# A change to a kernel

A Trainium2 kernel in Tile. Each change is traced through the code before it is run; then its result is given, and at the end why.

## The inputs

From the reference program:

~~~python
D_MODEL = 1024
BATCH = 1
SEQ = 512
DEPTH = 2
HEAD_DIM = 128
N_MEM_TOK = 256
MEM_HEADS = 4
MEM_W = MEM_HEADS * HEAD_DIM
A_GROUPS = ((128, 1), (512, 4), (2048, 16))
N_A_GROUPS = len(A_GROUPS)
A_HEADS = 8
A_W = A_HEADS * HEAD_DIM
B_Q_HEADS = 8
B_KV_HEADS = 2
B_GROUP = B_Q_HEADS // B_KV_HEADS
B_W = B_Q_HEADS * HEAD_DIM
B_KV_W = B_KV_HEADS * HEAD_DIM
MIX_W = A_W
BRANCH_W = MIX_W + MEM_W
IN_A = 3 * N_A_GROUPS * A_W + MEM_W + BRANCH_W
IN_B = B_W + 2 * B_KV_W + MEM_W + BRANCH_W
ROPE_THETA = 500000.0
ROT_DIM_A = HEAD_DIM // 4
AXIAL_THETA = 10000.0
GRID_W = 64
Q_BLOCK = 128
EPS = 1e-6
N_A = (DEPTH + 1) // 2
N_B = DEPTH // 2
kernel_name = 'hybrid_dilated_axial_gqa_encoder'
_drawn_inputs = setup_inputs
def setup_inputs(seed: int = 0) -> dict:
    key = jax.random.key(seed)
    ks = jax.random.split(key, 16)
    nrm = jax.random.normal
    f32 = jnp.float32
    return {
        'x': nrm(ks[0], (BATCH, SEQ, D_MODEL), f32),
        'mem': nrm(ks[1], (BATCH, N_MEM_TOK, D_MODEL), f32),
        'norm_g': 1.0 + 0.01 * nrm(ks[2], (DEPTH, D_MODEL), f32),
        'mem_norm_g': 1.0 + 0.01 * nrm(ks[3], (DEPTH, D_MODEL), f32),
        'w_mem_kv': nrm(ks[4], (DEPTH, D_MODEL, 2 * MEM_W), f32) * D_MODEL ** -0.5,
        'mem_qn_g': 1.0 + 0.01 * nrm(ks[5], (DEPTH, HEAD_DIM), f32),
        'mem_kn_g': 1.0 + 0.01 * nrm(ks[6], (DEPTH, HEAD_DIM), f32),
        'w_out': nrm(ks[7], (DEPTH, BRANCH_W, D_MODEL), f32) * BRANCH_W ** -0.5,
        'w_in_a': nrm(ks[8], (N_A, D_MODEL, IN_A), f32) * D_MODEL ** -0.5,
        'qn_a': 1.0 + 0.01 * nrm(ks[9], (N_A, N_A_GROUPS, HEAD_DIM), f32),
        'kn_a': 1.0 + 0.01 * nrm(ks[10], (N_A, N_A_GROUPS, HEAD_DIM), f32),
        'w_in_b': nrm(ks[11], (N_B, D_MODEL, IN_B), f32) * D_MODEL ** -0.5,
        'qn_b': 1.0 + 0.01 * nrm(ks[12], (N_B, HEAD_DIM), f32),
        'kn_b': 1.0 + 0.01 * nrm(ks[13], (N_B, HEAD_DIM), f32),
    }
def setup_inputs(seed=0):
    import zlib
    import numpy as np
    out = dict(_drawn_inputs(seed))
    spreads = {}
    factors = {'norm_g': 8.0,
     'mem_norm_g': 8.0,
     'mem_qn_g': 8.0,
     'mem_kn_g': 8.0,
     'qn_a': 8.0,
     'kn_a': 8.0,
     'qn_b': 8.0,
     'kn_b': 8.0}
    for name, (base, spread) in spreads.items():
        noise = np.random.default_rng([zlib.crc32(name.encode()), seed]).standard_normal(out[name].shape)
        drawn = base * np.exp(spread * noise) if base else spread * noise
        out[name] = __import__('jax').numpy.asarray(drawn.astype(out[name].dtype))
    for name, factor in factors.items():
        out[name] = (out[name] * factor).astype(out[name].dtype)
    return out
~~~

## The kernel

This version passes the check below. Parts that the changes do not touch are left out, as marked.

~~~python
import math
from contextlib import ExitStack
import numpy as np
import concourse.bass as bass
import concourse.tile as tile
from concourse import mybir
from concourse._compat import with_exitstack
F32 = mybir.dt.float32
F32R = mybir.dt.float32r
AF = mybir.ActivationFunctionType
ALU = mybir.AluOpType
AX = mybir.AxisListType
PSUM = bass.MemoryType.PSUM
DRAM = bass.MemoryType.DRAM
D, S, NM = 1024, 512, 256
# ... lines 16 to 32 stand in the diff
        except StopIteration:
            q.remove(t)
    def tick(self, bulk=None):
        self.slot += 1
        for t in list(self.urgent):
            if t[0] <= self.slot:
                self._step(self.urgent, t)
        n = bulk or BULK
        for t in self.bulk[:ACTIVE]:
# ... lines 42 to 47 stand in the diff
@with_exitstack
def trunk_kernel(ctx: ExitStack, tc: tile.TileContext, x, mem, wall, norm_g, mem_norm_g, gcol,
                 qn_a, kn_a, qn_b, kn_b, ident_d, mask_d, tab_a, tab_b, out):
    nc = tc.nc
    V, A, G, T = nc.vector, nc.scalar, nc.gpsimd, nc.tensor
    pool = ctx.enter_context(tc.tile_pool(name="pool", bufs=1))
    small = ctx.enter_context(tc.tile_pool(name="small", bufs=6))
    psum = ctx.enter_context(tc.tile_pool(name="psum", bufs=4, space=PSUM))
    dram = ctx.enter_context(tc.tile_pool(name="dram", bufs=4, space=DRAM))
    ctx.enter_context(tc.manual_schedule())
    drv = Driver()
    def big(dt=F32, name="big"):
# ... lines 60 to 67 stand in the diff
        return psum.tile([128, 512], F32, tag="at", name=name, bufs=4)
    def sm(n, name):
        return small.tile([128, n], F32, tag="sm%d" % n, name=name)
    def split(hi, lo, src, act=True):
        if act:
            A.copy(hi, src)
        else:
            V.tensor_copy(hi, src)
        V.tensor_tensor(lo, src, hi.bitcast(F32), ALU.subtract)
    def mm3(o, lh, ll, rh, rl, start, stop):
        T.matmul(o, lh, rh, start=start, stop=False, skip_group_check=True)
# ... lines 79 to 85 stand in the diff
        if i < n_pieces:
            count["dma"] += 1
# ... lines 88 to 102 stand in the diff
        r = []
        for _ in range(2):
            wh, wo = ready.pop(0)
            r += [(wh[:, k], wo[:, k]) for k in range(2)]
# ... lines 107 to 112 stand in the diff
                if pre:
                    pre(u, b)
# ... lines 115 to 127 stand in the diff
        e = sm(n, "mse")
        G.tensor_scalar(e, ss, EPS, None, ALU.add)
        G.tensor_tensor(r, e, half[:, 0:n], ALU.pow)
        return r
# ... lines 132 to 165 stand in the diff
        def group(w, u, b, p):
            for k in range(4):
                kk = 4 * u + k
                mm3(p, sels[b](act, 0, kk), sels[b](act, 1, kk), w[k][0], w[k][1], kk == 0, kk == 7)
        chunk(2, len(sels), group, evac, pre)
    def proj_e(act, evac):
        def group(w, u, b, p):
# ... lines 173 to 179 stand in the diff
        for j in range(n):
            jk = small.tile([128, 128], F32, tag="junk", name="junk", bufs=2)
            A.activation(jk, p[:, j * 128:(j + 1) * 128], AF.Square, scale=QS, accum_out=ss[:, j:j + 1])
        return rstd_of(ss, n)
    def head_mul(p, r, n=4):
        xn = s2(name="xn").rearrange("p (a b) -> p a b", a=4)
        V.tensor_tensor(xn[:, 0:n], p.rearrange("p (a b) -> p a b", a=4)[:, 0:n],
                        r[:, 0:n, None].to_broadcast([128, n, 128]), ALU.mult)
        return xn
    def transpose4(xn, n=4):
        p = at("qT")
        for j in range(n):
            T.transpose(p[:, j * 128:(j + 1) * 128], xn[:, j, :], ident)
        return p.rearrange("p (a b) -> p a b", a=4)
    gq_m = [gc[:, 6 + i:7 + i] for i in range(2)]
# ... lines 195 to 216 stand in the diff
            yield 1
            xn = head_mul(p, r)
# ... lines 219 to 232 stand in the diff
    def mem_q(layer, pre=None):
        qh = big(F32R, "qmh").rearrange("p (h t) -> p h t", h=4)
# ... lines 235 to 291 stand in the diff
            t = big(F32R, "y").rearrange("p (h a t) -> p h a t", h=2, a=2)
            yt += [(t[:, i, 0], t[:, i, 1]) for i in range(2)]
        def ev(b, p):
            t = s2(name="th")
            A.activation(t, p, AF.Tanh, scale=0.5)
            yield 1
            V.scalar_tensor_tensor(t, t, 1.0, p, ALU.add, ALU.mult)
            while len(os) <= first + b:
# ... lines 300 to 306 stand in the diff
        for n in range(2):
            def group(w, u, b, p):
                cs = slice(b * 128, (b + 1) * 128)
                while any(ys[4 * u + k] is None for k in range(4)):
                    drv.tick()
                for k in range(4):
                    kk = 4 * u + k
                    mm3(p, ys[kk][0][:, cs], ys[kk][1][:, cs], w[k][0], w[k][1], kk == 0, kk == 11)
# ... lines 315 to 332 stand in the diff
    nc.sync.dma_start(mask, mask_d)
    nc.sync.dma_start(tabA, tab_a.rearrange("p (a b c d) -> p a b c d", a=2, b=2, c=4))
# ... lines 335 to 358 stand in the diff
                n1(3)
                n2(2)
            if b == 1:
                n3(2)
                n2(3)
            if b == 2:
                n3(3)
    def setup():
        V.tensor_scalar(gc[:, 0:3], gc[:, 0:3], QS, None, ALU.mult)
        V.tensor_scalar(gc[:, 6:8], gc[:, 6:8], QS, None, ALU.mult)
        V.memset(gc[0:32, 0:6], 1.0)
        V.tensor_scalar(grA[:, 0], grA[:, 0], QS, None, ALU.mult)
        yield 1
        for g in range(3):
            for qk in range(2):
                for cs_ in range(2):
                    G.tensor_tensor(ropeA[:, g, qk, cs_], tabA[:, min(g, 1), cs_],
                                    grA[:, qk, g, None, :].to_broadcast([128, 4, 32]), ALU.mult)
# ... lines 377 to 388 stand in the diff
    km, vm = mem_kv(0, M)
    om, oa = [], []
    drv.later(mem_attn(qmh, qml, km, vm, om), 3)
    def qk_chunk(g):
        t = big(name="qkT").rearrange("p (h t) -> p h t", h=4)
        def ev(b, p):
# ... lines 395 to 397 left out
            ta = small.tile([128, 4, 32], F32, tag="ta", name="ta", bufs=2)
            tb_ = small.tile([128, 4, 32], F32, tag="tb", name="tb", bufs=2)
            for i, (rt, cs_) in enumerate(((ta, 0), (tb_, 1))):
                for qk in range(2):
                    hs = slice(2 * qk, 2 * qk + 2)
                    G.tensor_tensor(rt[:, hs], xn[:, hs, 0:32],
                                    ropeA[:, g, qk, cs_, b, None, :].to_broadcast([128, 2, 32]), ALU.mult)
            yield 1
            V.tensor_tensor(xn[:, :, 0:16], ta[:, :, 0:16], tb_[:, :, 16:32], ALU.subtract)
            V.tensor_tensor(xn[:, :, 16:32], ta[:, :, 16:32], tb_[:, :, 0:16], ALU.add)
# ... lines 408 to 415 stand in the diff
        t = big(name="v").rearrange("p (b e) -> p b e", b=4)
        def ev(b, p):
# ... lines 418 to 426 stand in the diff
    def attn_a(qk, vs, hv):
        st = small.tile([128, 2, 2, 2, 4], F32, tag="st", name="st", bufs=2)
        prob = []
        todo = []
        def exps():
            for dst, o, j, b, c0, c1 in todo:
                A.activation(dst[:, b, c0:c1], dst[:, b, c0:c1], AF.Exp, bias=st[:, o, j, 0, b:b + 1],
                             scale=-1.0, accum_out=st[:, o, j, 1, b:b + 1])
            todo.clear()
        for j in range(2):
            pt = big(name="p").rearrange("p (o b k) -> p o b k", o=2, b=4)
            prob.append(pt)
            G.memset(pt[:, 0, 0, 0:64], 0.0)
            G.memset(pt[:, 0, 3, 192:256], 0.0)
            for o in range(2):
                dst = pt[:, o]
# ... lines 443 to 448 stand in the diff
                        if o == 0:
                            lo, hi = max(0, 128 * b - 64), min(S, 128 * b + 192)
                            c0 = lo - (128 * b - 64)
                            c1 = c0 + hi - lo
                            T.matmul(sp[:, i, c0:c1], qk[0][:, j, qs], qk[0][:, 2 + j, lo:hi],
                                     start=True, stop=True, skip_group_check=True)
                        else:
                            c0, c1 = 0, 256
# ... lines 457 to 465 stand in the diff
        exps()
        yield 1
        ds = dram.tile([S, 2, 4], F32, name="ds")
        nat_v = ds.rearrange("(b p) o s -> p b o s", b=4)
        str_v = ds.rearrange("(p b) o s -> p b o s", b=4)
        stp = small.tile([128, 2, 4, 4], F32, tag="stp", name="stp", bufs=2)
        oth = small.tile([128, 2, 4, 4], F32, tag="oth", name="oth", bufs=2)
        V.tensor_copy(stp, st.rearrange("p o j s b -> p o b (j s)"))
# ... lines 474 to 482 left out
        nm = sm(16, "nmM")
        V.tensor_tensor(nm, own[:, :, 0], oth_[:, :, 0], ALU.min)
        d = small.tile([128, 2, 16], F32, tag="d", name="d", bufs=2)
        V.tensor_tensor(d[:, 0], nm, own[:, :, 0], ALU.subtract)
        V.tensor_tensor(d[:, 1], nm, oth_[:, :, 0], ALU.subtract)
        e = small.tile([128, 2, 16], F32, tag="e", name="e", bufs=2)
        A.activation(e, d, AF.Exp)
        yield 1
        w = small.tile([128, 2, 16], F32, tag="w", name="w", bufs=2)
        V.tensor_tensor(w[:, 0], e[:, 0], own[:, :, 1], ALU.mult)
        V.tensor_tensor(w[:, 1], e[:, 1], oth_[:, :, 1], ALU.mult)
        dn = sm(16, "dn")
        V.tensor_tensor(dn, w[:, 0], w[:, 1], ALU.add)
        rd = sm(16, "rd")
        V.reciprocal(rd, dn)
        c = small.tile([128, 2, 4, 2], F32, tag="c", name="c", bufs=2)
        V.tensor_tensor(c.rearrange("p o b j -> p (o b j)"), e[:, 0], rd, ALU.mult)
        while len(vs) < 3:
# ... lines 501 to 503 left out
        pts, rs = {}, [osum("oa"), osum("oa")]
        for i in range(len(items) + 2):
            if i < len(items):
                j, o = items[i]
                pp = prob[j][:, o]
                for b in range(4):
                    c0, c1 = (64 if o == 0 and b == 0 else 0), (192 if o == 0 and b == 3 else 256)
                    V.tensor_scalar(pp[:, b, c0:c1], pp[:, b, c0:c1], c[:, o, b, j:j + 1], None, ALU.mult)
            if i >= 2:
                j, o = items[i - 2]
                hs = slice((hv + j) * 128, (hv + j + 1) * 128)
                oo = at("oo")
                for b in range(4):
                    cs = slice(b * 128, (b + 1) * 128)
# ... lines 518 to 528 stand in the diff
                pts[j, o] = []
                for k in range(2):
                    pt = at("pt")
# ... lines 532 to 541 stand in the diff
        vs = []
        for pr in range(2):
            qk = [qk_chunk(g) for g in range(3)]
            drv.later(attn_a(qk, vs, 2 * pr), 4)
            if pr == 0:
                for g in range(3):
                    vs.append(v_chunk(g))
    ys = [None] * 12
    gate_chunk(om, 0, ys, 0)
# ... lines 551 to 560 stand in the diff
    def load_x(src):
        def ld(i):
            n, b = divmod(i, 4)
            xr[i] = s2(name="xr")
            nc.sync.dma_start(xr[i], src[b * 128:(b + 1) * 128, n * 512:(n + 1) * 512])
        return ld
    ldx = load_x(x)
    def ev_o(n, b, p):
        i = 4 * n + b
        if i == 0:
            ldx(0)
            ldx(1)
# ... lines 573 to 593 stand in the diff
    qmh, qml = mem_q(1)
    om, ob = [], []
    drv.later(mem_attn(qmh, qml, km, vm, om), 3)
    ropeB = big(name="ropeB").rearrange("p (q c b e) -> p q c b e", q=2, c=2, b=4)
    tb_raw = s2(name="tbraw").rearrange("p (c b e) -> p c b e", c=2, b=4)
    nc.sync.dma_start(tb_raw, tab_b.rearrange("p (c b e) -> p c b e", c=2, b=4))
    grB = s2(name="grB")[:, 0:256].rearrange("p (a e) -> p a e", a=2)
    nc.sync.dma_start(grB[:, 0], qn_b.to_broadcast([128, 128]))
    nc.sync.dma_start(grB[:, 1], kn_b.to_broadcast([128, 128]))
    def setup_b():
        V.tensor_scalar(grB[:, 0], grB[:, 0], QS, None, ALU.mult)
        for qk in range(2):
            for cs_ in range(2):
                G.tensor_tensor(ropeB[:, qk, cs_].rearrange("p b (h e) -> p b h e", h=2),
                                tb_raw[:, cs_, :, None, :].to_broadcast([128, 4, 2, 64]),
                                grB[:, qk].rearrange("p (h e) -> p h e", h=2)[:, None].to_broadcast([128, 4, 2, 64]), ALU.mult)
        yield 1
    drv.spawn(setup_b(), 2)
    def rope_b(xn, n, qk, b):
        ta = s2(name="ta").rearrange("p (a b) -> p a b", a=4)
        sb = s2(name="sb").rearrange("p (a b) -> p a b", a=4)
        V.tensor_tensor(ta[:, 0:n], xn[:, 0:n], ropeB[:, qk, 0, b, None, :].to_broadcast([128, n, 128]), ALU.mult)
        G.tensor_tensor(sb[:, 0:n], xn[:, 0:n], ropeB[:, qk, 1, b, None, :].to_broadcast([128, n, 128]), ALU.mult)
        yield 1
        V.tensor_tensor(xn[:, 0:n, 0:64], ta[:, 0:n, 0:64], sb[:, 0:n, 64:128], ALU.subtract)
        V.tensor_tensor(xn[:, 0:n, 64:128], ta[:, 0:n, 64:128], sb[:, 0:n, 0:64], ALU.add)
# ... lines 620 to 677 stand in the diff
        def ev_q(b, p, qh=qh, ql=ql):
            r = head_sq(p)
            yield 1
            xn = head_mul(p, r)
# ... lines 682 to 688 stand in the diff
    gate_chunk(ob, 0, ys, 4)
    gate_chunk(ob, 4, ys, 8)
    gate_chunk(om, 0, ys, 0)
    ldx = load_x(x1d)
    def ev_o2(n, b, p):
        i = 4 * n + b
        if i == 0:
            ldx(0)
            ldx(1)
            yield 1
        if i + 2 < 8:
            ldx(i + 2)
        V.tensor_tensor(xr[i], p, xr[i], ALU.add)
        nc.scalar.dma_start(out[b * 128:(b + 1) * 128, n * 512:(n + 1) * 512], xr[i])
        yield 1
    out_proj(ys, ev_o2)
    drv.drain()
def _pieces(w):
    k = w.shape[0]
    return w.reshape(k // 256, 2, 128, 512).transpose(0, 2, 1, 3).reshape(k // 256, 128, 1024)
def _weights(w_in_a, w_in_b, w_mem_kv, w_out):
    wa, wb = w_in_a[0], w_in_b[0]
    out = []
    def cols(w, *starts, n=512):
        out.append(_pieces(np.concatenate([w[:, s:s + n] for s in starts], axis=1)))
    def w_o(w):
        for c in range(2):
            p = w[:, c * 512:(c + 1) * 512]
            out.append(_pieces(np.concatenate([p[1024:], p[:1024]], axis=0)))
# ... lines 718 to 720 left out
    for hf in range(2):
        for pr in range(2):
            for g in range(3):
                q0 = g * 1024 + (4 * hf + 2 * pr) * 128
                cols(wa, q0, 3072 + q0, n=256)
            if pr == 0:
# ... lines 727 to 729 left out
        cols(wa, s)
    w_o(w_out[0])
    cols(w_mem_kv[1], 0)
    cols(w_mem_kv[1], 512)
    cols(wb, 1536)
    cols(wb, 1024)
    cols(wb, 0)
    cols(wb, 512)
    for s in (2048, 2048 + 512, 2048 + 1024):
        cols(wb, s)
    w_o(w_out[1])
    return np.ascontiguousarray(np.concatenate(out, axis=0))
def _constants():
    def inv(dim, theta):
        e = -np.arange(0, dim, 2, dtype=np.float32) / np.float32(dim)
        return (np.float64(theta) ** e.astype(np.float64)).astype(np.float32)
    pos = np.arange(S)
    ang = pos.astype(np.float32)[:, None] * inv(32, 500000.0)[None, :]
    tok = np.stack([np.arange(S).reshape(4, 128).T, np.arange(S).reshape(128, 4)], axis=1)
    a = ang[tok].astype(np.float64)
    tab_a = np.stack([np.cos(a), np.sin(a)], axis=2)
    tab_a = np.concatenate([tab_a, tab_a], axis=-1).astype(np.float32).reshape(128, 512)
    iv = inv(64, 10000.0)
    angb = np.concatenate([(pos // 64).astype(np.float32)[:, None] * iv, (pos % 64).astype(np.float32)[:, None] * iv], axis=1)
    b = angb[tok[:, 0]].astype(np.float64)
    tab_b = np.stack([np.cos(b), np.sin(b)], axis=1).astype(np.float32).reshape(128, 512)
# ... lines 756 to 759 left out
    ok_s = np.concatenate([np.abs(p - k) <= 64, (p - k) % 4 == 0], axis=1)
    mask = np.where(np.concatenate([ok_l, ok_s], axis=1), 0.0, -1e30).astype(np.float32)
    return np.eye(128, dtype=np.float32), mask, tab_a, tab_b
def _arrays(inputs):
    f = {k: np.asarray(v) for k, v in inputs.items()}
    ident, mask, tab_a, tab_b = _constants()
    gcol = np.stack([f["qn_a"][0, 0], f["qn_a"][0, 1], f["qn_a"][0, 2], f["kn_a"][0, 0], f["kn_a"][0, 1], f["kn_a"][0, 2],
                     f["mem_qn_g"][0], f["mem_qn_g"][1], f["mem_kn_g"][0], f["mem_kn_g"][1]], axis=1)
    return {
        "x": f["x"][0], "mem": f["mem"][0],
        "wall": _weights(f["w_in_a"], f["w_in_b"], f["w_mem_kv"], f["w_out"]),
        "norm_g": f["norm_g"], "mem_norm_g": f["mem_norm_g"], "gcol": np.ascontiguousarray(gcol),
        "qn_a": f["qn_a"], "kn_a": f["kn_a"], "qn_b": f["qn_b"], "kn_b": f["kn_b"],
        "ident": ident, "mask": mask, "tab_a": tab_a, "tab_b": tab_b,
    }
# ... lines 775 to 781 stand in the diff
        arrays[f"in_{name}_dram"] = a
        args.append(nc.dram_tensor(f"in_{name}_dram", a.shape, mybir.dt.from_np(a.dtype), kind="ExternalInput").ap())
    args.append(nc.dram_tensor("out_0_dram", (S, D), F32, kind="ExternalOutput").ap())
    with tile.TileContext(nc) as tc:
        trunk_kernel(tc, *args)
    r = _run(nc, [arrays], core_ids=[0])
    return r.results[0]["out_0_dram"].reshape(1, S, D)
~~~

## The check

Each version is built for the chip and then run in the instruction-level simulator with its race detector on. The run must end, and the outputs must be finite and agree with the reference within bounds. A version can fail by a data race, a semaphore race, a deadlock, NaN or inf, wrong values, a read of memory that it has not written, or a refusal by the build. The simulator fills memory that was never written with NaN and refuses most reads of bytes that still belong to an earlier tile. Tile gives a tile its slot at its first write; tiles of one tag take their slots in the order in which the code first writes them, while other ready work may be reordered; a deadlock over slots is found when the kernel is built.

## Change 1, to the kernel above

~~~diff
--- before.py
+++ after.py
@@ -16,17 +16,20 @@
 EPS = 1e-6
 QS = 128 ** -0.5
 TCKW = {}
-NBIG, NS2, NWL = 14, 9, 3
+NBIG, NS2, NWL, SCRATCH = 10, 10, 3, 4096
 BULK, ACTIVE = 2, 1
 class Driver:
     def __init__(self):
         self.slot = 0
         self.urgent = []
         self.bulk = []
+        self.after = []
     def spawn(self, gen, delay=0):
         self.urgent.append([self.slot + delay, gen])
     def later(self, gen, delay=0):
         self.bulk.append([self.slot + delay, gen])
+    def late(self, f):
+        self.after.append(f)
     def _step(self, q, t):
         try:
             t[0] = self.slot + max(1, next(t[1]))
@@ -42,6 +45,9 @@
             if n and t[0] <= self.slot:
                 self._step(self.bulk, t)
                 n -= 1
+        for f in self.after:
+            f()
+        self.after = []
     def drain(self):
         while self.urgent or self.bulk:
             self.tick(ACTIVE)
@@ -60,8 +66,8 @@
         return pool.tile([128, 2048], dt, tag="big", name=name, bufs=NBIG)
     def s2(dt=F32, name="s2"):
         return pool.tile([128, 512], dt, tag="s2", name=name, bufs=NS2)
-    def osum(name):
-        return pool.tile([128, S], F32, tag="osum", name=name, bufs=12)
+    def osum(name, dt=F32):
+        return pool.tile([128, S], dt, tag="osum", name=name, bufs=12)
     def pj(name="pj"):
         return psum.tile([128, 512], F32, tag="pj", name=name, bufs=4)
     def at(name="at"):
@@ -79,7 +85,7 @@
         T.matmul(o, lh, rl, start=False, stop=False, skip_group_check=True)
         T.matmul(o, ll, rh, start=False, stop=stop, skip_group_check=True)
     n_pieces = wall.shape[0]
-    landed, ready = [], []
+    landed, half_split, ready = [], [], []
     count = {"dma": 0, "split": 0}
     def w_dma():
         i = count["dma"]
@@ -88,15 +94,18 @@
             wl = pool.tile([128, 1024], F32, tag="wl", name="wl", bufs=NWL)
             nc.sync.dma_start(wl, wall[i])
             landed.append(wl)
-    def w_split():
+    def w_hi():
         if count["split"] < n_pieces:
             count["split"] += 1
             wl = landed.pop(0)
             wh = pool.tile([128, 2, 512], F32R, tag="wh", name="wh", bufs=4)
             wo = pool.tile([128, 2, 512], F32R, tag="wo", name="wo", bufs=4)
-            fl = wh.rearrange("p a b -> p (a b)")
-            A.copy(fl, wl)
-            V.tensor_tensor(wo.rearrange("p a b -> p (a b)"), wl, fl.bitcast(F32), ALU.subtract)
+            A.copy(wh.rearrange("p a b -> p (a b)"), wl)
+            half_split.append((wl, wh, wo))
+    def w_lo():
+        if half_split:
+            wl, wh, wo = half_split.pop(0)
+            V.tensor_tensor(wo.rearrange("p a b -> p (a b)"), wl, wh.rearrange("p a b -> p (a b)").bitcast(F32), ALU.subtract)
             ready.append((wh, wo))
             w_dma()
     def w_unit():
@@ -107,6 +116,7 @@
         return r
     def chunk(units, nb, group, evac, pre=None):
         ps = [None] * nb
+        steps = {4: [[w_hi], [w_hi, w_lo], [w_lo], []], 2: [[w_hi, w_hi, w_lo], [w_lo]]}
         for u in range(units):
             w = w_unit()
             for b in range(nb):
@@ -115,13 +125,10 @@
                 if u == 0:
                     ps[b] = pj()
                 group(w, u, b, ps[b])
-                if nb == 4:
-                    if b in (0, 1):
-                        w_split()
-                else:
-                    w_split()
+                for f in steps[nb][b]:
+                    f()
                 if u == units - 1:
-                    drv.spawn(evac(b, ps[b]), 1)
+                    drv.spawn(evac(b, ps[b]), 2)
                 drv.tick()
     def rstd_of(ss, n):
         r = sm(n, "rstd")
@@ -132,34 +139,41 @@
     ident = pool.tile([128, 128], F32, name="ident")
     mask = pool.tile([128, 512], F32, name="mask")
     gc = pool.tile([128, 10], F32, name="gc")
+    ropeA = pool.tile([128, 3, 2, 2, 4, 32], F32, name="ropeA")
     half = pool.tile([128, 8], F32, name="half")
     V.memset(half, -0.5)
     class Act:
-        def __init__(self, n, name):
-            per = 2048 // n
-            self.tiles = [[big(F32R, name).rearrange("p (k t) -> p k t", t=n) for _ in range(8 // per)] for _ in range(2)]
-            self.part = [[t[:, k] for t in ts for k in range(per)] for ts in self.tiles]
-            self.per = per
+        def __init__(self, tiles):
+            self.tiles = tiles
+            self.part = [[t[:, k] for t in ts for k in range(t.shape[1])] for ts in tiles]
         def block(self, part, j, cs):
-            k = 4 * j
-            return self.tiles[part][k // self.per][:, k % self.per:k % self.per + 4, cs]
+            ts = self.tiles[part]
+            per = ts[0].shape[1]
+            return ts[4 * j // per][:, 4 * j % per:4 * j % per + 4, cs]
+    def act_x():
+        return Act([[pool.tile([128, 4, S + 64], F32R, tag="h", name="h", bufs=4) for _ in range(2)] for _ in range(2)])
+    def act_m():
+        return Act([[big(F32R, "mT").rearrange("p (k t) -> p k t", k=8)] for _ in range(2)])
     def norm_1(xb):
-        ss = sm(1, "ss")
-        xg = big(name="xg")[:, 0:1024]
-        A.activation(xg, xb, AF.Square, scale=1.0 / 32.0, accum_out=ss)
-        return xg, rstd_of(ss, 1)
-    def norm_2(xb, xg, r, row):
-        V.scalar_tensor_tensor(xg, xb, r, row, ALU.mult, ALU.mult)
-    def norm_3(xg, dst, c0, j):
+        ss = sm(2, "ss")
+        for j in range(2):
+            A.activation(at("sq"), xb[j], AF.Square, scale=1.0 / 32.0, accum_out=ss[:, j:j + 1])
+        r, e = sm(1, "rstd"), sm(1, "mse")
+        G.tensor_tensor(e, ss[:, 0:1], ss[:, 1:2], ALU.add)
+        return rstd_of(e, 1)
+    def norm_2(xb, r, row):
+        for j in range(2):
+            V.scalar_tensor_tensor(xb[j], xb[j], r, row[:, j * 512:(j + 1) * 512], ALU.mult, ALU.mult)
+    def norm_3(xb, dst, c0, j):
         p = at("xT")
         for k in range(4):
-            T.transpose(p[:, k * 128:(k + 1) * 128], xg[:, (4 * j + k) * 128:(4 * j + k + 1) * 128], ident)
+            T.transpose(p[:, k * 128:(k + 1) * 128], xb[j][:, k * 128:(k + 1) * 128], ident)
         cs = slice(c0, c0 + 128)
         split(dst.block(0, j, cs), dst.block(1, j, cs), p.rearrange("p (k t) -> p k t", k=4))
     def nat(b):
         return lambda act, p, k: act.part[p][k][:, b * 128:(b + 1) * 128]
     def strided(c):
-        return lambda act, p, k: act.part[p][k].rearrange("p (a c) -> p a c", c=4)[:, :, c]
+        return lambda act, p, k: act.part[p][k][:, 0:S].rearrange("p (a c) -> p a c", c=4)[:, :, c]
     NAT = [nat(b) for b in range(4)]
     STR = [strided(b) for b in range(4)]
     def proj_t(act, sels, evac, pre=None):
@@ -173,7 +187,7 @@
             cs = slice(b * 128, (b + 1) * 128)
             for k in range(4):
                 kk = 4 * u + k
-                mm3(p, w[k][0][:, cs], w[k][1][:, cs], act.part[0][kk], act.part[1][kk], kk == 0, kk == 7)
+                mm3(p, w[k][0][:, cs], w[k][1][:, cs], act.part[0][kk][:, 0:S], act.part[1][kk][:, 0:S], kk == 0, kk == 7)
         chunk(2, 4, group, evac)
     def head_sq(p, n=4):
         ss = sm(n, "hss")
@@ -195,22 +209,20 @@
     gk_m = [gc[:, 8 + i:9 + i] for i in range(2)]
     def mem_norm(M, row, layer):
         nc.sync.dma_start(row, mem_norm_g[layer:layer + 1, :].to_broadcast([128, D]))
-        t = big(name="m").rearrange("p (b d) -> p b d", b=2)
-        for b in range(2):
-            nc.sync.dma_start(t[:, b], mem[b * 128:(b + 1) * 128, :])
-        yield 3
-        n = [norm_1(t[:, b]) for b in range(2)]
-        yield 1
-        for b in range(2):
-            norm_2(t[:, b], *n[b], row)
-        yield 1
+        t = [[osum("m") for _ in range(2)] for _ in range(2)]
         for b in range(2):
             for j in range(2):
-                norm_3(n[b][0], M, b * 128, j)
-            yield 1
-    def scaled_split(hi, lo, q, g):
-        A.activation(hi, q, AF.Copy, scale=g)
-        V.scalar_tensor_tensor(lo, q, g, hi.bitcast(F32), ALU.mult, ALU.subtract)
+                nc.sync.dma_start(t[b][j], mem[b * 128:(b + 1) * 128, j * 512:(j + 1) * 512])
+        yield 3
+        n = [norm_1(t[b]) for b in range(2)]
+        yield 1
+        for b in range(2):
+            norm_2(t[b], n[b], row)
+        yield 1
+        for b in range(2):
+            for j in range(2):
+                norm_3(t[b], M, b * 128, j)
+            yield 1
     def ev_norm_t(dst, gain):
         def ev(b, p):
             r = head_sq(p)
@@ -219,14 +231,17 @@
             yield 1
             q = transpose4(xn)
             cs = slice(b * 128, (b + 1) * 128)
-            scaled_split(dst[0][:, :, cs], dst[1][:, :, cs], q, gain)
+            drv.late(lambda: A.activation(dst[0][:, :, cs], q, AF.Copy, scale=gain))
+            yield 1
+            V.scalar_tensor_tensor(dst[1][:, :, cs], q, gain, dst[0][:, :, cs].bitcast(F32), ALU.mult, ALU.subtract)
         return ev
     def mem_kv(layer, M):
         kt_ = big(F32R, "kmT").rearrange("p (a h t) -> p a h t", a=2, h=4)
         vt_ = big(F32R, "vm").rearrange("p (a b e) -> p a b e", a=2, b=2)
         def ev_v(b, p):
-            split(vt_[:, 0, b], vt_[:, 1, b], p)
-            yield 1
+            A.copy(vt_[:, 0, b], p)
+            yield 1
+            V.tensor_tensor(vt_[:, 1, b], p, vt_[:, 0, b].bitcast(F32), ALU.subtract)
         proj_t(M, NAT[:2], ev_norm_t((kt_[:, 0], kt_[:, 1]), gk_m[layer]))
         proj_t(M, NAT[:2], ev_v)
         return kt_, vt_
@@ -235,57 +250,66 @@
         ql = big(F32R, "qml").rearrange("p (h t) -> p h t", h=4)
         proj_t(H, NAT, ev_norm_t((qh, ql), gq_m[layer]), pre)
         return qh, ql
-    def pipeline(n, stages):
-        for t in range(n + len(stages) - 1):
-            for k in reversed(range(len(stages))):
+    def pipeline(n, *stages):
+        last = max(k for k, _, _ in stages)
+        for t in range(n + last):
+            for k, f, late in stages:
                 if 0 <= t - k < n:
-                    stages[k](t - k)
+                    if late:
+                        drv.late(lambda f=f, i=t - k: f(i))
+                    else:
+                        f(t - k)
             yield 1
     def mem_attn(qh, ql, km, vm, res):
-        pr, pts = {}, {}
-        def s0(i):
+        sc, pr, pts, tp, oo = {}, {}, {}, {}, {}
+        def score(i):
             h, b2 = divmod(i, 2)
-            sp = at("sm").rearrange("p (b k) -> p b k", b=2)
-            nm, den = sm(2, "nmm"), sm(2, "denm")
+            sp = sc[i] = at("sm").rearrange("p (b k) -> p b k", b=2)
             for j in range(2):
                 cs = slice((2 * b2 + j) * 128, (2 * b2 + j + 1) * 128)
                 mm3(sp[:, j, :], qh[:, h, cs], ql[:, h, cs], km[:, 0, h, :], km[:, 1, h, :], True, True)
-            V.tensor_reduce(nm, sp, axis=AX.X, op=ALU.max, negate=True)
-            pp = s2(name="pm").rearrange("p (b k) -> p b k", b=2)
+        def top(i):
+            pr[i] = (sm(2, "nmm"), sm(2, "denm"), s2(name="pm").rearrange("p (b k) -> p b k", b=2))
+            V.tensor_reduce(pr[i][0], sc[i], axis=AX.X, op=ALU.max, negate=True)
+        def exps(i):
+            nm, den, pp = pr[i]
+            sp = sc.pop(i)
             for j in range(2):
                 A.activation(pp[:, j], sp[:, j], AF.Exp, bias=nm[:, j:j + 1], accum_out=den[:, j:j + 1])
-            pr[i] = pp, den
-        def s1(i):
-            pp, den = pr[i]
+        def scale(i):
+            _, den, pp = pr[i]
             rd = sm(2, "rdm")
             V.reciprocal(rd, den)
             for j in range(2):
                 V.tensor_scalar(pp[:, j], pp[:, j], rd[:, j:j + 1], None, ALU.mult)
-        def s2_(i):
-            h, b2 = divmod(i, 2)
-            pp = pr.pop(i)[0]
-            if b2 == 0:
-                pts[h] = [[s2(F32R, "pmT") for _ in range(2)] for _ in range(2)]
-            pt = at("pmt").rearrange("p (k q) -> p k q", k=2)
+        def turn(i):
+            pp = pr.pop(i)[2]
+            pts[i] = [osum("pmT", F32R).rearrange("p (k q) -> p k q", k=2) for _ in range(2)]
+            pt = tp[i] = at("pmt").rearrange("p (k q) -> p k q", k=2)
             for k in range(2):
                 for j in range(2):
                     T.transpose(pt[:, k, j * 128:(j + 1) * 128], pp[:, j, k * 128:(k + 1) * 128], ident)
-            for k in range(2):
-                cs = slice(b2 * 256, b2 * 256 + 256)
-                split(pts[h][k][0][:, cs], pts[h][k][1][:, cs], pt[:, k, :])
-        def s3(i):
+        def hi(i):
+            A.copy(pts[i][0], tp[i])
+        def lo(i):
+            V.tensor_tensor(pts[i][1], tp.pop(i), pts[i][0].bitcast(F32), ALU.subtract)
+        def pv(i):
             h, b2 = divmod(i, 2)
+            p = pts.pop(i)
             if b2 == 0:
-                return
-            p = pts.pop(h)
-            o = at("om")
+                oo[h] = at("om")
             for k in range(2):
                 hs = slice(h * 128, (h + 1) * 128)
-                mm3(o, vm[:, 0, k, hs], vm[:, 1, k, hs], p[k][0], p[k][1], k == 0, k == 1)
-            os = osum("om")
-            A.copy(os, o)
-            res.append(os)
-        yield from pipeline(8, [s0, s1, s2_, s3])
+                mm3(oo[h][:, b2 * 256:b2 * 256 + 256], vm[:, 0, k, hs], vm[:, 1, k, hs], p[0][:, k], p[1][:, k],
+                    k == 0, k == 1)
+        def out_(i):
+            h, b2 = divmod(i, 2)
+            if b2:
+                os = osum("om")
+                A.copy(os, oo.pop(h))
+                res.append(os)
+        yield from pipeline(8, (0, score, 0), (5, pv, 0), (3, turn, 0), (4, lo, 0), (2, scale, 0), (1, exps, 0),
+                            (0, top, 1), (3, hi, 1), (5, out_, 1))
     def gate_chunk(os, first, ys, at_):
         yt = []
         for _ in range(2):
@@ -300,7 +324,9 @@
                 yield 1
             V.scalar_tensor_tensor(t, t, 0.5, os[first + b], ALU.mult, ALU.mult)
             yield 1
-            split(yt[b][0], yt[b][1], t)
+            A.copy(yt[b][0], t)
+            yield 1
+            V.tensor_tensor(yt[b][1], t, yt[b][0].bitcast(F32), ALU.subtract)
             ys[at_ + b] = yt[b]
         proj_e(H, ev)
     def out_proj(ys, evac):
@@ -315,18 +341,17 @@
             chunk(3, 4, group, lambda b, p, n=n: evac(n, b, p))
     xt = []
     rows = big(name="nrow").rearrange("p (b d) -> p b d", b=2)
-    for t2 in range(2):
-        t = big(name="x").rearrange("p (b d) -> p b d", b=2)
-        for i in range(2):
-            tb = 2 * t2 + i
-            nc.sync.dma_start(t[:, i], x[tb * 128:(tb + 1) * 128, :])
-            if tb == 0:
-                nc.scalar.dma_start(rows[:, 0], norm_g[0:1, :].to_broadcast([128, D]))
-                nc.scalar.dma_start(ident, ident_d)
-            if tb == 1:
-                w_dma()
-                w_dma()
-            xt.append(t[:, i])
+    for tb in range(4):
+        t = [osum("x") for _ in range(2)]
+        for j in range(2):
+            nc.sync.dma_start(t[j], x[tb * 128:(tb + 1) * 128, j * 512:(j + 1) * 512])
+        if tb == 0:
+            nc.scalar.dma_start(rows[:, 0], norm_g[0:1, :].to_broadcast([128, D]))
+            nc.scalar.dma_start(ident, ident_d)
+        if tb == 1:
+            w_dma()
+            w_dma()
+        xt.append(t)
     tabA = s2(name="tabA").rearrange("p (a b c d) -> p a b c d", a=2, b=2, c=4)
     grA = s2(name="grA")[:, 0:192].rearrange("p (a b c) -> p a b c", a=2, b=3)
     nc.sync.dma_start(gc, gcol)
@@ -335,24 +360,26 @@
     nc.sync.dma_start(grA[:, 0], qn_a[0:1, :, 0:32].to_broadcast([128, 3, 32]))
     nc.sync.dma_start(grA[:, 1], kn_a[0:1, :, 0:32].to_broadcast([128, 3, 32]))
     w_dma()
-    H = Act(S, "h")
+    H = act_x()
     nst = {}
     def n1(tb):
         nst[tb] = norm_1(xt[tb])
     def n2(tb):
-        norm_2(xt[tb], *nst[tb], rows[:, 0])
+        norm_2(xt[tb], nst[tb], rows[:, 0])
     def n3(tb):
         for j in range(2):
-            norm_3(nst[tb][0], H, tb * 128, j)
+            norm_3(xt[tb], H, tb * 128, j)
     n1(0)
     n1(1)
     n2(0)
     n3(0)
-    w_split()
+    w_hi()
+    w_lo()
     n1(2)
     n2(1)
     n3(1)
-    w_split()
+    w_hi()
+    w_lo()
     def pre(u, b):
         if u == 0:
             if b == 0:
@@ -377,12 +404,9 @@
             yield 1
         for p in range(2):
             for j in range(2):
-                V.tensor_copy(vw[:, p, 4 * j:4 * j + 4, 0:64], H.block(p, j, slice(448, 512)).bitcast(F32))
-                V.tensor_copy(vw[:, p, 4 * j:4 * j + 4, 64:128], H.block(p, j, slice(0, 64)).bitcast(F32))
-            yield 1
-    ropeA = big(name="ropeA")[:, 0:1536].rearrange("p (g q c b e) -> p g q c b e", g=3, q=2, c=2, b=4)
-    vw = big(F32R, "vw").rearrange("p (a k t) -> p a k t", a=2, k=8)
-    M = Act(NM, "mT")
+                V.tensor_copy(H.block(p, j, slice(S, S + 64)), H.block(p, j, slice(0, 64)).bitcast(F32))
+            yield 1
+    M = act_m()
     drv.spawn(mem_norm(M, rows[:, 1], 0), 1)
     drv.spawn(setup(), 4)
     qmh, qml = mem_q(0, pre)
@@ -408,8 +432,8 @@
             yield 1
             q = transpose4(xn)
             cs = slice(b * 128, (b + 1) * 128)
-            A.activation(t[:, 0:2, cs], q[:, 0:2], AF.Copy, scale=gc[:, g:g + 1])
-            V.tensor_scalar(t[:, 2:4, cs], q[:, 2:4], gc[:, 3 + g:4 + g], None, ALU.mult)
+            drv.late(lambda: A.activation(t[:, 0:2, cs], q[:, 0:2], AF.Copy, scale=gc[:, g:g + 1]))
+            drv.late(lambda: V.tensor_scalar(t[:, 2:4, cs], q[:, 2:4], gc[:, 3 + g:4 + g], None, ALU.mult))
         proj_t(H, NAT if g == 0 else STR, ev)
         return t
     def v_chunk(g):
@@ -418,9 +442,8 @@
             A.copy(t[:, b], p)
             yield 1
         def sel(b):
-            if b:
-                return lambda act, p, k: act.part[p][k][:, 128 * b - 64:128 * b + 64]
-            return lambda act, p, k: vw[:, p, k]
+            c0 = (128 * b - 64) % S
+            return lambda act, p, k: act.part[p][k][:, c0:c0 + 128]
         proj_t(H, [sel(b) for b in range(4)] if g == 0 else STR, ev)
         return t
     MB = 3.0e38
@@ -443,6 +466,7 @@
                 new = []
                 for b2 in range(2):
                     sp = at("sa").rearrange("p (b k) -> p b k", b=2)
+                    mine = []
                     for i in range(2):
                         b = 2 * b2 + i
                         qs = slice(b * 128, (b + 1) * 128)
@@ -457,9 +481,13 @@
                             for gg in range(2):
                                 T.matmul(sp[:, i, gg * 128:(gg + 1) * 128], qk[1 + gg][:, j, qs],
                                          qk[1 + gg][:, 2 + j, qs], start=True, stop=True, skip_group_check=True)
-                        V.tensor_tensor_reduce(dst[:, b, c0:c1], sp[:, i, c0:c1], mask[:, o * 256 + c0:o * 256 + c1],
-                                               -1.0, MB, ALU.add, ALU.min, st[:, o, j, 0, b:b + 1])
-                        new.append((dst, o, j, b, c0, c1))
+                        mine.append((dst, o, j, b, c0, c1))
+                    def top(mine=mine, sp=sp, dst=dst, o=o, j=j):
+                        for i, (_, _, _, b, c0, c1) in enumerate(mine):
+                            V.tensor_tensor_reduce(dst[:, b, c0:c1], sp[:, i, c0:c1], mask[:, o * 256 + c0:o * 256 + c1],
+                                                   -1.0, MB, ALU.add, ALU.min, st[:, o, j, 0, b:b + 1])
+                    drv.late(top)
+                    new += mine
                 exps()
                 todo += new
                 yield 1
@@ -518,11 +546,13 @@
                     for k in range(2):
                         lhs = vs[0][:, (b + k) % 4, hs] if o == 0 else vs[1 + k][:, b, hs]
                         T.matmul(oo[:, cs], lhs, pts[j, o][k][:, cs], start=(k == 0), stop=(k == 1), skip_group_check=True)
-                if o:
-                    A.copy(rs[j].rearrange("p (a b) -> p a b", b=4), oo.rearrange("p (b a) -> p a b", b=4))
-                else:
-                    V.tensor_tensor(rs[j], oo, rs[j], ALU.add)
-                    oa.append(rs[j])
+                def comb(j=j, o=o, oo=oo):
+                    if o:
+                        A.copy(rs[j].rearrange("p (a b) -> p a b", b=4), oo.rearrange("p (b a) -> p a b", b=4))
+                    else:
+                        V.tensor_tensor(rs[j], oo, rs[j], ALU.add)
+                        oa.append(rs[j])
+                drv.late(comb)
             if 1 <= i <= len(items):
                 j, o = items[i - 1]
                 pp = prob[j][:, o]
@@ -532,10 +562,7 @@
                     for b in range(4):
                         T.transpose(pt[:, b * 128:(b + 1) * 128], pp[:, b, k * 128:(k + 1) * 128], ident)
                     r = s2(name="pT")
-                    if k == 0:
-                        A.copy(r, pt)
-                    else:
-                        V.tensor_copy(r, pt)
+                    drv.late(lambda r=r, pt=pt, k=k: A.copy(r, pt) if k == 0 else V.tensor_copy(r, pt))
                     pts[j, o].append(r)
             yield 1
     for hf in range(2):
@@ -551,10 +578,7 @@
     gate_chunk(oa, 0, ys, 4)
     gate_chunk(oa, 4, ys, 8)
     x1d = dram.tile([S, D], F32, name="x1d", bufs=1)
-    x1 = []
-    for _ in range(2):
-        t = big(name="x1").rearrange("p (b d) -> p b d", b=2)
-        x1 += [t[:, 0], t[:, 1]]
+    x1 = [[None, None] for _ in range(4)]
     rows = big(name="nrow").rearrange("p (b d) -> p b d", b=2)
     nc.sync.dma_start(rows[:, 0], norm_g[1:2, :].to_broadcast([128, D]))
     xr = {}
@@ -573,21 +597,20 @@
             yield 1
         if i + 2 < 8:
             ldx(i + 2)
-        cs = slice(n * 512, (n + 1) * 512)
-        V.tensor_tensor(x1[b][:, cs], p, xr[i], ALU.add)
-        nc.sync.dma_start(x1d[b * 128:(b + 1) * 128, cs], x1[b][:, cs])
+        x1[b][n] = osum("x1")
+        V.tensor_tensor(x1[b][n], p, xr[i], ALU.add)
+        yield 1
+        nc.sync.dma_start(x1d[b * 128:(b + 1) * 128, n * 512:(n + 1) * 512], x1[b][n])
         if n:
-            xg, r = norm_1(x1[b])
-            yield 1
-            norm_2(x1[b], xg, r, rows[:, 0])
+            r = norm_1(x1[b])
+            yield 1
+            norm_2(x1[b], r, rows[:, 0])
             yield 1
             for j in range(2):
-                norm_3(xg, H2, b * 128, j)
-        else:
-            yield 1
-    M = Act(NM, "mT")
+                norm_3(x1[b], H2, b * 128, j)
+    M = act_m()
     drv.spawn(mem_norm(M, rows[:, 1], 1), 8)
-    H2 = Act(S, "h")
+    H2 = act_x()
     out_proj(ys, ev_o)
     H = H2
     km, vm = mem_kv(1, M)
@@ -620,58 +643,72 @@
         yield 1
     kbT = big(F32R, "kbT").rearrange("p (a h t) -> p a h t", a=2, h=2)
     vb = big(F32R, "vb").rearrange("p (a b e) -> p a b e", a=2, b=4)
+    def late_split(hi, lo, src):
+        drv.late(lambda: A.copy(hi, src))
+        yield 1
+        V.tensor_tensor(lo, src, hi.bitcast(F32), ALU.subtract)
     def ev_kv(b, p):
         r = head_sq(p, 2)
-        split(vb[:, 0, b], vb[:, 1, b], p[:, 256:512])
+        A.copy(vb[:, 0, b], p[:, 256:512])
         yield 1
         xn = head_mul(p, r, 2)
+        V.tensor_tensor(vb[:, 1, b], p[:, 256:512], vb[:, 0, b].bitcast(F32), ALU.subtract)
         yield from rope_b(xn, 2, 1, b)
         q = transpose4(xn, 2)
         cs = slice(b * 128, (b + 1) * 128)
-        split(kbT[:, 0, :, cs], kbT[:, 1, :, cs], q[:, 0:2])
+        yield from late_split(kbT[:, 0, :, cs], kbT[:, 1, :, cs], q[:, 0:2])
     proj_t(H, NAT, ev_kv)
     def attn_b(qh, ql, kvh):
-        pr, pts, rs = {}, {}, {}
-        def s0(i):
+        sc, pr, pts, tp, rs, oo = {}, {}, {}, {}, {}, {}
+        def score(i):
             h, b = divmod(i, 4)
             cs = slice(b * 128, (b + 1) * 128)
-            sp = at("sb")
-            mm3(sp, qh[:, h, cs], ql[:, h, cs], kbT[:, 0, kvh], kbT[:, 1, kvh], True, True)
-            nm, den = sm(1, "nmb"), sm(1, "denb")
-            V.tensor_reduce(nm, sp, axis=AX.X, op=ALU.max, negate=True)
-            pp = s2(name="pb")
-            A.activation(pp, sp, AF.Exp, bias=nm, accum_out=den)
-            pr[i] = pp, den
-        def s1(i):
-            pp, den = pr[i]
+            sc[i] = at("sb")
+            mm3(sc[i], qh[:, h, cs], ql[:, h, cs], kbT[:, 0, kvh], kbT[:, 1, kvh], True, True)
+        def top(i):
+            pr[i] = sm(1, "nmb"), sm(1, "denb"), s2(name="pb")
+            V.tensor_reduce(pr[i][0], sc[i], axis=AX.X, op=ALU.max, negate=True)
+        def exps(i):
+            nm, den, pp = pr[i]
+            A.activation(pp, sc.pop(i), AF.Exp, bias=nm, accum_out=den)
+        def scale(i):
+            _, den, pp = pr[i]
             rd = sm(1, "rdb")
             V.reciprocal(rd, den)
             V.tensor_scalar(pp, pp, rd, None, ALU.mult)
-        def s2_(i):
+        def turn(i):
             b2, j = divmod(i, 2)
-            pp = pr.pop(i)[0]
+            pp = pr.pop(i)[2]
             if j == 0:
                 pts[b2] = big(F32R, "pbT").rearrange("p (a k q) -> p a k q", a=2, k=4)
-            pt = at("ptb").rearrange("p (k q) -> p k q", k=4)
+            tp[i] = at("ptb").rearrange("p (k q) -> p k q", k=4)
             for k in range(4):
-                T.transpose(pt[:, k, :], pp[:, k * 128:(k + 1) * 128], ident)
+                T.transpose(tp[i][:, k, :], pp[:, k * 128:(k + 1) * 128], ident)
+        def hi(i):
+            b2, j = divmod(i, 2)
+            A.copy(pts[b2][:, 0, :, j * 128:(j + 1) * 128], tp[i])
+        def lo(i):
+            b2, j = divmod(i, 2)
             qs = slice(j * 128, (j + 1) * 128)
-            split(pts[b2][:, 0, :, qs], pts[b2][:, 1, :, qs], pt)
-        def s3(i):
+            V.tensor_tensor(pts[b2][:, 1, :, qs], tp.pop(i), pts[b2][:, 0, :, qs].bitcast(F32), ALU.subtract)
+        def pv(i):
             h, b = divmod(i, 4)
-            if b % 2 == 0:
-                return
-            pT = pts.pop(i // 2)
+            if b % 2:
+                pT = pts.pop(i // 2)
+                o = oo[i] = at("ob")[:, 0:256]
+                es = slice(kvh * 128, (kvh + 1) * 128)
+                for k in range(4):
+                    mm3(o, vb[:, 0, k, es], vb[:, 1, k, es], pT[:, 0, k], pT[:, 1, k], k == 0, k == 3)
+        def out_(i):
+            h, b = divmod(i, 4)
             if b == 1:
                 rs[h] = osum("ob")
-            o = at("ob")[:, 0:256]
-            es = slice(kvh * 128, (kvh + 1) * 128)
-            for k in range(4):
-                mm3(o, vb[:, 0, k, es], vb[:, 1, k, es], pT[:, 0, k], pT[:, 1, k], k == 0, k == 3)
-            A.copy(rs[h][:, (b - 1) * 128:(b + 1) * 128], o)
+            if b % 2:
+                A.copy(rs[h][:, (b - 1) * 128:(b + 1) * 128], oo.pop(i))
             if b == 3:
                 ob.append(rs[h])
-        yield from pipeline(16, [s0, s1, s2_, s3])
+        yield from pipeline(16, (0, score, 0), (3, turn, 0), (5, pv, 0), (4, lo, 0), (2, scale, 0), (1, exps, 0),
+                            (0, top, 1), (3, hi, 1), (5, out_, 1))
     for kvh in range(2):
         qh = big(F32R, "qbh").rearrange("p (h t) -> p h t", h=4)
         ql = big(F32R, "qbl").rearrange("p (h t) -> p h t", h=4)
@@ -682,7 +719,7 @@
             yield from rope_b(xn, 4, 0, b)
             q = transpose4(xn)
             cs = slice(b * 128, (b + 1) * 128)
-            split(qh[:, :, cs], ql[:, :, cs], q)
+            yield from late_split(qh[:, :, cs], ql[:, :, cs], q)
         proj_t(H, NAT, ev_q)
         drv.later(attn_b(qh, ql, kvh), 5)
     ys = [None] * 12
@@ -775,7 +812,7 @@
 def kernel(**inputs):
     import concourse.bacc as _bacc
     from concourse.bass_utils import run_bass_kernel_spmd as _run
-    nc = _bacc.Bacc("TRN2", target_bir_lowering=False, num_devices=1)
+    nc = _bacc.Bacc("TRN2", target_bir_lowering=False, num_devices=1, dynamic_dma_scratch_size=SCRATCH)
     arrays, args = {}, []
     for name, a in _arrays(inputs).items():
         a = np.ascontiguousarray(a)
~~~

### Trace

1. The diff, in order.
- Constants: `NBIG` 14 to 10, `NS2` 9 to 10, new `SCRATCH` 4096. `Driver.late` queues closures that run at the end of the same `tick`.
- `osum` takes a dtype. `w_split` becomes `w_hi` and `w_lo` through `half_split`; the evac delay becomes 2.
- `ropeA` gets its own tile. H moves to tag `h` (4 buffers of 4 x 576 floats, 64 wrap columns replacing `vw`). M is two `big` tiles.
- `norm_1` squares into PSUM `at("sq")`; x, m and x1 use `osum` halves.
- `ev_norm_t`, `ev_v`, the gate, `ev_kv` and `ev_q` split hi and lo over two ticks.
- `mem_attn` and `attn_b` become six-deep pipelines, and `attn_a` defers its readers.
- `Bacc` gets `dynamic_dma_scratch_size=SCRATCH`.

2. Does SBUF still fit? Bytes per partition: `big` 114688 to 81920 (-32768), `s2` +2048, `h` 4 x 9216 = +36864, `ropeA` 1536 floats = +6144. The net is +12288. The scratch falls from the 16 KiB that the Trainium skill's SBUF page gives to 4096, also 12288. The margin is the one the passing version had. The printed DMAs are issued from sync and scalar, and that page ties the carveout to SWDGE, so the smaller scratch has no printed user.

3. Weights. `steps[4]` per unit is hi; hi, lo; lo; none. That gives two hi and two lo, FIFO through `half_split`, and `ready` gains two. `steps[2]` runs hi, hi, lo, then lo: also two. The startup pair primes `ready`. `wh` has 4 buffers: two in use, two being filled. Closed.

4. Wrap columns. `sel(0)` has c0 = (0-64) % 512 = 448 and reads 448:576. `setup` writes 512:576 from 0:64, the bytes `vw` held. `proj_e` slices `0:S`, and `strided` slices `0:S`. `setup` starts by slot 4, long before `v_chunk(0)`. `M.block(part, 1, cs)` has per = 8, so index 0, rows 4:8. Correct.

5. `norm_1`: each half is scaled by 1/32 before the square, and the two sums are added on GpSimd from SBUF. `r` there is never written and never read; `rstd_of` creates its own. ScalarE may write fp32 PSUM. Values agree.

6. Are late closures bound to the right objects? `pipeline` binds `f` and `i`; `top`, `comb` and the copy lambda bind by default arguments. `ev_norm_t` uses generator locals and runs before the next slot. `exps` in `attn_a` uses `todo` from the previous tick, after its `top`. Closed.

7. PSUM groups: `oo[h]` in `mem_attn` holds columns 0:256 and 256:512. The first half is completed (k = 0, 1) before the second half's start clears the bank's bits, so no partial sum is overwritten. The same holds for `oo` in `attn_a`, block by block.

8. Do 10 `big` slots suffice in the first layer? In the steady phase `v` is 3, `p` is 2, `qkT` is 3. New `qkT` tiles are written after the previous scores finish, so about 8 are live. The first gates add 2 `y` tiles each while `qkT` frees. No clear excess.

9. Second layer, by slots, with 0 at the end of `mem_q(1)`. `mem_attn` runs 3..15. KV takes 1..8, q0 9..16, q1 17..24. `attn_b` 0 starts at 21, has 16+5 = 21 steps, and ends at 42. `attn_b` 1 starts at 43. `gate_chunk(ob,0)` takes 25..32, `gate_chunk(ob,4)` 33..40, `gate_chunk(om,0)` 41..48.

10. First writes of `y`. `ob[0]` is appended at 29 and `ob[2]` at 37, so y1 is written at 32 and y2 at 39. `om` is complete, so its evacs start at 46+b and copy at 48+b: y5 at 48, y6 at 50. `ob[4]` comes at t = 8 of `attn_b` 1, slot 51, so y3 is written at 53. `out_proj` reads every `ys` again for n = 1, so none is released in between.

11. Live `big` tiles at slot 53 (t = 10): kbT, vb, qbh, qbl of kvh 1 (scores run to t = 15), y1, y2, y5, y6: eight. `pbT` for pair i is first written by `hi(i)` late in tick i+3 and last read by `pv(i+1)` in tick i+6. Pairs 4 and 6 are live: ten. y3 is the eleventh; its `A.copy` needs `pv(5)`, later in this slot.

12. Can that clear? `pv(5)` needs an `at` bank: S9, T6, S10, T7 occupy four, and `lo(6)` on VectorE can free T6. With a free pool it clears.

13. The next one: late in slot 54 (t = 11), `hi(8)` on ScalarE first writes `pbT` 8. Live are kbT, vb, qbh, qbl, y1, y2, y3, y5, y6, `pbT` 6: ten. It waits for `pv(7)`, in tick 12. There `score(12)` and `turn(9)` precede `pv(7)` on TensorE. `at` holds S11, whose `exps(11)` is behind `hi(8)` on ScalarE, and T8, whose reader is `hi(8)` itself. S12 and T9 take the other two. `pv(7)` calls `at("ob")` and finds none of the four free. So `hi(8)` waits for `pv(7)`, `pv(7)` for an `at` bank, and that bank for ScalarE behind `hi(8)`.

14. Would the old code meet this? It had 14 `big` slots, and H's four were released after the last gate projection. Eleven fitted. Now H's memory is under tag `h` and cannot serve `big`.

15. `s2` at slot 49: four waiting `th`, three of `om`, two or three `pb`: at most 10 of 10. Tight but met. `osum`: om 4 and ob 8 make 12. Met.

16. Forecast: values, coverage and space close. The fault met is the slot cycle of step 13, under `manual_schedule` with the queues in code order; only a reordering that lifts `exps(11)` above `hi(8)` would avoid it. A deadlock over `big` and `at` slots, found at the build, is the likeliest result.

Verdict before the run: it deadlocks (chance of passing: 35 in 100).

### Result

The version deadlocked.

~~~text
DeadlockException: Deadlock detected!
Tile pbT_9120 (needed by I-9135, InstTensorCopy from kernel.py::689) is waiting for a slot of tag 'big' of pool 'pool' (bufs=10); all of that tag's slots are held by kbT_6974, pbT_9030, qbh_7687, qbl_7688, vb_6975, y_7973, y_7974, y_8368, y_8679, y_8680.
Tile wl_9285 (needed by I-9286, InstDMACopy from kernel.py::95) is waiting for a slot of tag 'wl' (without tag= or offset=, a tile's tag is its name) of pool 'pool' (bufs=3); all of that tag's slots are held by wl_8862, wl_9113, wl_9150.
Tile ob_9161 (needed by I-9162, InstMatmult from kernel.py::84) is waiting for a slot of tag 'at' of pool 'psum' (bufs=4); all of that tag's slots are held by ptb_9121, ptb_9156, sb_9116, sb_9152.
If the tiles on a line above must be live at the same time, raise bufs= for their tag or give some of them another tag.
  line 822, in kernel: with tile.TileContext(nc) as tc:
~~~

## Trying a fix

Step 13 found this cycle. The message's pbT_9120 is its `pbT` 8; the 10 `big` holders are kbT_6974, vb_6975, qbh_7687, qbl_7688, pbT_9030 and five `y`. ob_9161 is its `pv(7)` bank, behind sb_9116, sb_9152, ptb_9121 and ptb_9156.

~~~diff
--- before.py
+++ after.py
@@ -311,8 +311,8 @@
         yield from pipeline(8, (0, score, 0), (5, pv, 0), (3, turn, 0), (4, lo, 0), (2, scale, 0), (1, exps, 0),
                             (0, top, 1), (3, hi, 1), (5, out_, 1))
-    def gate_chunk(os, first, ys, at_):
+    def gate_chunk(os, first, ys, at_, tag="big", bufs=NBIG):
         yt = []
         for _ in range(2):
-            t = big(F32R, "y").rearrange("p (h a t) -> p h a t", h=2, a=2)
+            t = pool.tile([128, 2048], F32R, tag=tag, name="y", bufs=bufs).rearrange("p (h a t) -> p h a t", h=2, a=2)
             yt += [(t[:, i, 0], t[:, i, 1]) for i in range(2)]
         def ev(b, p):
@@ -725,5 +725,5 @@
     ys = [None] * 12
     gate_chunk(ob, 0, ys, 4)
-    gate_chunk(ob, 4, ys, 8)
+    gate_chunk(ob, 4, ys, 8, tag="h", bufs=4)
     gate_chunk(om, 0, ys, 0)
     ldx = load_x(x1d)
~~~

The two `y` tiles of `gate_chunk(ob, 4, ys, 8)` are first written from slot 53, after H's last read in slot 48, so tag `h` has four free slots of 9216 bytes. `big` then peaks at ten with `pbT` 8, and `pbT` 6 goes before `pbT` 10 comes. SBUF does not grow. The remaining risk is a later slot wait or a race that the deadlock hid; `s2` and `osum` needs stay within their `bufs` from there, so passing is likely. Chance of passing: 83 in 100.

The patched version passed the check.

The passing run confirms that moving one gate's two `y` tiles out of `big` breaks the cycle, and that the check finds no deadlock or race behind it; the patched version was not run on a chip. It cures the fault for the check, adds no instruction and keeps `NBIG` at 10. What it gives up is the separation of H's tag, whose four slots now also serve two `y` tiles. The sharing is safe here because H's last reads are issued before these `y` copies and do not depend on them. The default arguments leave every other gate in `big`. The two hunks were tested together.

## Why change 1 failed

The rule that decides comes from the message and the stated slot behaviour: a first write waits until one of its tag's `bufs` slots is free. Under `manual_schedule`, with the queues in code order, if the only last reader that could free one needs a bank that only work queued behind the blocked write can release, neither can move. Before the change, `big` had 14 slots, which hold the eleven tiles of step 13. The old `pipeline` also ran its deepest stage first, so `s3(7)`, the last reader of `pbT` 6, was issued before `s2_(8)` wrote `pbT` 8. The change issues `hi(8)` one tick before `pv(7)`.

On a chip. The build stops while the instructions are being ordered, so no program exists and nothing reaches a chip.

The trace in hindsight. The forecast was right. Step 13 decided it, resting on the slot count of steps 9 to 11, and the deciding steps 11 and 13 hold.

The result settles the doubt in step 16 about a reordering that would lift `exps(11)` above `hi(8)`: none came. The word "only" in step 16 is too strong: issuing `pv(7)` before `turn(9)` would leave it the fourth `at` bank, and that too would break the cycle. It also shows that the build got past step 12's tight point, the `y` copy waiting for `pv(5)`. Step 8's "about 8 are live" was an estimate; the reported stop lies later, in the second `attn_b`. The patched version passed, so the tight `s2` and `osum` counts of step 15 did not stop it either.

To carry over. When a pipeline gets deeper or reordered, or its shared tag gets fewer slots, list the holders at each first write. Then check whether the last reader that frees a slot itself waits, directly or through another tag such as a PSUM bank, for work queued behind the blocked write.
